# A change to a kernel

A Trainium2 kernel in raw Bass. Each change is traced through the code before it is run; then its result is given, and at the end why.

## The inputs

From the reference program:

~~~python
D_MODEL = 1024
BATCH = 1
SEQ = 512
DEPTH = 2
N_A = DEPTH // 2
N_B = DEPTH - N_A
PLE_DIM = 256
N_HEADS = 16
HEAD_DIM = 64
ROPE_DIM = 32
QK_DIM = HEAD_DIM + ROPE_DIM
Q_LORA = 384
KV_LORA = 256
MIX_WIDTH = N_HEADS * HEAD_DIM
MLA_IN = Q_LORA + KV_LORA + ROPE_DIM + MIX_WIDTH
SB_IN = 2 * MIX_WIDTH
ROPE_THETA = 10000.0
Q_BLOCK = 128
EPS = 1e-6
N_A_LAYERS = DEPTH // 2
N_B_LAYERS = DEPTH - N_A_LAYERS
CHUNK = 128
A_EXPAND = 2
A_WIDTH = A_EXPAND * D_MODEL
A_GROUPS = 16
A_GROUP_DIM = A_WIDTH // A_GROUPS
N_Q_HEADS = D_MODEL // HEAD_DIM
N_KV_HEADS = max(1, N_Q_HEADS // 8)
Q_PER_KV = N_Q_HEADS // N_KV_HEADS
B_WIDTH = N_Q_HEADS * HEAD_DIM
KV_WIDTH = N_KV_HEADS * HEAD_DIM
WINDOW = 128
EPS_2 = 1e-5
_drawn_inputs = setup_inputs
def setup_inputs(seed=0):
    out = dict(first_inputs(seed))
    for name, value in second_inputs(seed + 1).items():
        if name != "x":
            out[name + "_2"] = value
    return out
def setup_inputs(seed=0):
    import zlib
    import numpy as np
    out = dict(_drawn_inputs(seed))
    spreads = {}
    factors = {'mla_ln_g': 8.0,
     'mla_q_norm_g': 8.0,
     'mla_kv_norm_g': 8.0,
     'mla_q_head_g': 8.0,
     'mla_k_head_g': 8.0,
     'kv_ln_g': 8.0,
     'sb_ln_g': 8.0,
     'a_norm_g_2': 8.0,
     'a_ln_g_2': 31.36,
     'a_ln_b_2': 28.855,
     'a_bs_2': 8.0,
     'kv_norm_g_2': 23.258,
     'b_kv_2': 19.404,
     'b_norm_g_2': 21.512,
     'b_bq_2': 8.0,
     'b_sinks_2': 182.264,
     'final_norm_g_2': 20.359}
    for name, (base, spread) in spreads.items():
        noise = np.random.default_rng([zlib.crc32(name.encode()), seed]).standard_normal(out[name].shape)
        drawn = base * np.exp(spread * noise) if base else spread * noise
        out[name] = __import__('jax').numpy.asarray(drawn.astype(out[name].dtype))
    for name, factor in factors.items():
        out[name] = (out[name] * factor).astype(out[name].dtype)
    return out
~~~

## The kernel

This version passes the check below. Parts that the changes do not touch are left out, as marked.

~~~python
import numpy as np
from contextlib import ExitStack
import concourse.bass as bass
from concourse import mybir
F32 = mybir.dt.float32
F32R = mybir.dt.float32r
I32 = mybir.dt.int32
ALU = mybir.AluOpType
ACT = mybir.ActivationFunctionType
AX = mybir.AxisListType
P = 128
T = 512
MB = T // P
D = 1024
KD = D // P
HEADS = 16
PAIRS = HEADS // 2
HD = 64
ROPE = 32
QK = HD + ROPE
# ... lines 21 to 30 left out
KEY_COL = [0, 512, 896, 1152]
QRY_BANK = [(2, 0), (2, 128), (1, 0), (0, 0)]
QRY_COL = [0, 128, 384, 768]
TRI = 1280
PIECES = [([(1, 512, 384), (2, 896, 384)], 512, TRI), ([(0, 0, 512)], 0, 512)]
def constants():
# ... lines 37 to 56 left out
    at, cols = 0, {}
# ... lines 58 to 87 left out
def build(nc, ctx, ins, out, cols):
    sems = {}
    def S(name):
        if name not in sems:
            sems[name] = ctx.enter_context(nc.semaphore(name))
        return sems[name]
    base = 16512
    at = [base]
# ... lines 96 to 104 left out
    at[0] = (at[0] + 63) // 64 * 64
# ... lines 106 to 110 left out
    sg = keep("sg", [P, KD, T])
    tmp = [keep(f"tmp{s}", [P, T]) for s in range(2)]
    SGM = at[0]
    sgm = [keep(f"sgm{s}", [P, T]) for s in range(2)]
# ... lines 115 to 133 left out
    assert at[0] <= nc.sbuf_usable_end
    def put(name, shape, kb, dt=F32, of=None):
        off = (R2 if of is None else of) + int(kb * 1024)
        assert of is not None or off + int(np.prod(shape[1:])) * 4 <= R2 + R2_SIZE, name
        return nc.alloc_sbuf_tensor_at(name, shape, dt, offset=off)
    ps = [nc.alloc_psum_tensor(f"ps{b}", [P, T], F32) for b in range(8)]
# ... lines 140 to 142 left out
    masks = put("masks", [P, nmask], 12)
    p_tok = put("p_tok", [P, MB, PLE], 0, of=SGM)
    pTh, pTl = put("pTh", [P, 2, T], 52, F32R), put("pTl", [P, 2, T], 56, F32R)
    pe_out = [put("pe_out0", [P, KD, T], 0, of=SG), put("pe_out1", [P, KD, T], 32)]
    pTh0, pTl0 = put("pTh0", [P, 2, T], 36, F32R), put("pTl0", [P, 2, T], 40, F32R)
    cqh, cql = put("cqh", [P, 5, T], 0, F32R), put("cql", [P, 5, T], 10, F32R)
    q_tok = put("q_tok", [P, MB, HEADS * QK], 20)
    kv_tok = put("kv_tok", [P, PAIRS, MB, 4 * HD], 44)
    o_m = put("o_m", [P, PAIRS, 2 * T], 44, F32R)
# ... lines 152 to 163 stand in the diff
    head_g = put("head_g", [P, 2, QK], 76)
    rope_b = [put(f"rope_b{s}", [P, MB, ROPE], 84.5 + 0.5 * s) for s in range(2)]
    kT_sh = put("kT_sh", [P, KD, T], 32)
    v_sh = put("v_sh", [P, MB, D], 48)
    qT_sb = put("qT_sb", [P, KD, T], 64)
    k_both = [put(f"k_both{s}", [P, T], 12 + 2 * s, F32R) for s in range(2)]
    q_both = [put(f"q_both{s}", [P, T], 28 + 2 * s, F32R) for s in range(2)]
    q_low = [put("q_low", [P, T], 26, F32R), nc.alloc_sbuf_tensor_at("q_low1", [P, T], F32R, offset=SGM - 2048)]
    KQ = k_both, q_both, q_low
    k_both0 = [put(f"k_both0{s}", [P, T], 2 * s, F32R, of=SGM) for s in range(2)]
    q_both0 = [put(f"q_both0{s}", [P, T], 4 + 2 * s, F32R, of=SGM) for s in range(2)]
    q_low0 = [put("q_low0", [P, T], 8, F32R, of=SGM), q_low[1]]
    KQ0 = k_both0, q_both0, q_low0
    k_both1 = [put(f"k_both1{s}", [P, T], 25 + 2 * s, F32R, of=base) for s in range(2)]
    q_both1 = [put(f"q_both1{s}", [P, T], 32 + 32 * s, F32R) for s in range(2)]
    q_low1 = [put("q_low10", [P, T], 29, F32R, of=base), q_low[1]]
    KQ1 = k_both1, q_both1, q_low1
    def head_rows(s, other=False):
        return slice(HD * (s ^ other), HD * (s ^ other) + HD)
    v_pair2 = put("v_pair2", [P, MB, P], 10)
    sp = [put(f"sp{s}", [P, TRI], 5 * s) for s in range(2)]
    sp_h, sp_l = put("sp_h", [P, TRI], 16, F32R), put("sp_l", [P, TRI], 21, F32R)
    sp_0 = [put("sp_00", [P, TRI], 80), put("sp_01", [P, TRI], 0, of=base)]
    sp_h0 = [put(f"sp_h0{s}", [P, TRI], 5 + 10 * s, F32R, of=base) for s in range(2)]
    sp_l0 = [put(f"sp_l0{s}", [P, TRI], 10 + 10 * s, F32R, of=base) for s in range(2)]
# ... lines 189 to 229 left out
    q_ss, k_ss = little(HEADS, MB), little(HEADS, MB)
    mx, nb, ssum, rsum, esink = little(MB), little(MB), little(MB), little(MB), little(MB)
# ... lines 232 to 253 left out
    first_item, n_items = {}, 0
    for name, n in (("p0", 2), ("h_mla", 8), ("latent", 5), ("o_mla", 8), ("x0", 8), ("h_kv", 8), ("h_sb", 8), ("o_sb", 8),
                    ("p1", 2), ("x1", 8), ("h_g", 8), ("y", 16), ("h_bq", 8), ("h_bkv", 8), ("o_b", 8)):
        first_item[name] = n_items
# ... lines 258 to 299 left out
    lin, loads, n_groups = {}, [], 0
# ... lines 301 to 306 left out
        lin[L.name] = L
        L.load0, L.group0 = len(loads), n_groups
        L.read, L.read0 = read_by.get(L.name, (L.name + "_read", 0))
# ... lines 310 to 377 left out
    def _(pe):
# ... lines 379 to 382 left out
        def group(L, g, i=None, before={}):
            G = L.group0 + g
            for l, last in ((0, "o_read"), (1, "o2_read")):
                if G == lin[f"out{l}"].group0 + 1:
                    pe.wait_ge(S(last), HEADS)
# ... lines 388 to 393 left out
            if G == lin["b_out"].group0 + 1:
                pe.wait_ge(S("ow_read"), HEADS)
# ... lines 396 to 399 left out
            if G in norm_bank:
                pe.wait_ge(S("rstd_ok"), norm_bank[G])
            banks = ps[4 * (G % 2):4 * (G % 2) + 4]
            if G >= 2:
                pe.wait_ge(S(group_read[G - 2][0]), group_read[G - 2][1] + (0 if i is None else 8 * i))
# ... lines 405 to 412 left out
            for k in range(L.kt):
                r = L.load0 + g * L.lpg + k // 2
                if k % 2 == 0:
                    pe.wait_ge(S("lo_ready"), (r + 1) + (0 if i is None else 2 * L.lpg * i))
                pe.wait_ge(S("act_lo"), L.items[k] + 1)
# ... lines 418 to 449 left out
        def norm(r, G):
            bank = ps[4 * ((G + 1) % 2) + 3]
            def sums():
                pe.wait_ge(S(group_read[G - 1][0]), group_read[G - 1][1])
# ... lines 454 to 471 left out
        def x_columns(a, b):
            def do():
                if a == 0:
                    pe.wait_ge(S("gains_ok"), 2)
                    pe.wait_ge(S("act_lo"), 2)
# ... lines 477 to 512 left out
        def to_T(s, ring, sem, bank=6):
            for m in range(MB):
                t = pe.transpose(ps[bank][0:QK, m * P:(m + 1) * P], ring[s][:, m, :], ident)
            t.then_inc(S(sem), 1)
        def mla_q(h, s):
            pe.wait_ge(S("qk_ring"), 2 * h + 2)
            pe.wait_ge(S("kT_ok"), h)
            if h > 2:
                pe.wait_ge(S("o_read"), h - 2)
            to_T(s, q_ring, "qT_done")
        def mla_k(h, s):
            pe.wait_ge(S("qT_ok"), h + 1)
            to_T(s, k_ring, "kT_done")
        def mla_scores(h, s, first):
            pe.wait_ge(S("kT_ok"), h + 1)
            if not first:
                pe.wait_ge(S("exp_done"), MB * h)
            for j in reversed(range(MB)):
                b, c = QRY_BANK[j]
                n = (j + 1) * P
                pe.matmul(ps[b][:, c:c + n], qT[s][0:QK, j * P:(j + 1) * P], kT[s][0:QK, 0:n],
                          start=j != 0, stop=False, skip_group_check=True)
                pe.matmul(ps[b][:, c + j * P:c + n], ident_r[:, :], causal_r[:, :], start=False, stop=True, skip_group_check=True)\
# ... lines 536 to 543 stand in the diff
                    b, c = KEY_BANK[j]
# ... lines 545 to 560 stand in the diff
            mla_scores(h, s, first)
            if first:
                pe.wait_ge(S(group_read[G + 3][0]), group_read[G + 3][1])
            if not last:
                mla_q(h + 1, 1 - s)
            if i < PAIRS - 1:
                mla_gate_tile(lin["mla_gate1"], i, 7, 4 * s, 4 * s + 2)
            if not last:
                mla_k(h + 1, 1 - s)
# ... lines 570 to 576 stand in the diff
        def first_head():
            pe.wait_ge(S(group_read[G + 2][0]), group_read[G + 2][1])
            pe.wait_ge(S("masks_ok"), 5)
            pe.wait_ge(S("qk_ring"), 2)
            to_T(0, q_ring, "qT_done", 3)
            to_T(0, k_ring, "kT_done", 2)
        linear("kv_up", late={1: first_head})
        for h in range(HEADS):
            mla_step(h, h % 2, h // 2)
        def on_the_way(l):
            assert lin[f"out{l}"].group0 % 2 == 0
            def spatial_weights():
                pe.wait_ge(S("o2_read"), HEADS)
                pe.wait_ge(S("src_ready"), source(first_item["p1"] + 1))
                pe.wait_ge(S("ws_in"), 16)
                for g in range(GROUPS):
                    t = pe.transpose(ps[4 + g // 4][:, (g % 4) * P:(g % 4 + 1) * P], ws_tok[:, g, :], ident)
                    if g % 4 == 3:
# ... lines 595 to 602 stand in the diff
        linear("sh_v")
        linear("sb_gate")
        def sb_scores(s, kq):
            kb, qb, ql = kq[0][s], kq[1][s], kq[2][s]
            for j in reversed(range(MB)):
                b, c = KEY_BANK[j]
                n = T - j * P
                bank = ps[3 * s + b]
                kk, qq = slice(j * P, (j + 1) * P), slice(j * P, T)
                pe.matmul(bank[:, c:c + n], kb[:, kk], qb[:, qq], start=j != 2, stop=False, skip_group_check=True)
                pe.matmul(bank[:, c:c + n], kb[:, kk], ql[:, qq], start=False, stop=False, skip_group_check=True)
                t = pe.matmul(bank[:, c:c + P], ident_r[:, :], strict_r[:, :], start=False, stop=False, skip_group_check=True)
                if j < 2:
                    t.then_inc(S("z_done"), 1)
        def sb_tails(h, s, first=False):
            _, sp_h, sp_l = soft_parts(s, first)
            for j in reversed(range(MB)):
# ... lines 620 to 629 left out
        def sb_values(h, s, pair):
            pe.wait_ge(S("a_done"), h + 1)
            pe.wait_ge(S("v2_ok"), pair + 1)
# ... lines 633 to 638 left out
        def sb_step(h, s, pair, scores=True):
# ... lines 640 to 646 left out
        G = lin["sb_q"].group0
        assert G % 2 == 0
        def q_tile(j, a, b):
            L = lin["sb_q2"]
            r = L.load0 + j
            if a == 0:
                pe.wait_ge(S("lo_ready"), r + 1)
                if j < 2:
                    pe.wait_ge(S(group_read[G - 1][0]), group_read[G - 1][1])
# ... lines 656 to 694 left out
        def ws_sums():
            G = lin["g_v"].group0
            pe.wait_ge(S("ws_ok"), 4)
            pe.wait_ge(S(group_read[G][0]), group_read[G][1])
# ... lines 699 to 718 left out
        G = lin["b_q1"].group0
        assert G % 2 == 0
        def keys_and_q():
            pe.wait_ge(S(group_read[G - 1][0]), group_read[G - 1][1])
# ... lines 723 to 752 left out
        def win_values(h, s, e, first=False):
# ... lines 754 to 761 left out
        def win_q(i, bank=W_Q):
# ... lines 763 to 782 left out
        def win_step(h):
            i, s = h // 2, h % 2
            gate = i + 1 < PAIRS
# ... lines 786 to 813 left out
        pe.wait_ge(S("wexp_done"), HEADS)
        linear("b_out", before={1: lambda: win_values(HEADS - 1, 1, 1)})
        for k in range(KD):
            pe.wait_ge(S("fin_ready"), k + 1)
            if k % 4 == 0:
                G = lin["b_out"].group0 + k // 4
                pe.wait_ge(S(group_read[G][0]), group_read[G][1])
            if k == 5:
                for n, (sem, count, t) in enumerate((("acc_done", 7 * 4 + 6, acc), ("sq_done", 8 * 4 + 8, sq[1]))):
                    pe.wait_ge(S(sem), count)
                    for m in range(MB):
                        last = pe.matmul(result_bank(3, 1)[:, T - MB + m:T - MB + m + 1], t[:, m * P:(m + 1) * P], ones[:, 0:1],
                                         start=n == m == 0, stop=n == 1, skip_group_check=True)
                last.then_inc(S("norm_done"), 1)
# ... lines 828 to 832 left out
    def _(act):
        link = Chain(act, S("act_chain"))
# ... lines 835 to 839 left out
        def split(r, i=None):
# ... lines 841 to 847 left out
            act.activation(slab(w_hi[r % 2], L, nk, w), slab(stage[r % 4], L, nk, w), ACT.Copy).then_inc(S("hi_ready"), 1)
        def hi(s):
# ... lines 850 to 854 left out
            else:
                act.wait_ge(S("src_ready"), source(s))
                act.activation(h, src, ACT.Copy).then_inc(S("act_hi"), 1)
        def used(name):
            act.wait_ge(S("ring_used"), end_load(name))
        def group_done(L, g, i=None):
            act.wait_ge(S("ring_used"), L.load0 + (g + 1) * L.lpg + (0 if i is None else i * 2 * L.lpg))
        def linear(name, read=None, extra=(), first=None, further=False, near=False):
# ... lines 863 to 903 left out
        def silu_gate(L, g, n, bank):
            k = 4 * g + n
            act.wait_ge(S(L.read), k + 1)
            act.activation(sg[:, k, :], sg[:, k, :], ACT.Silu).then_inc(S("sg_ready"), 1)
        def copy_to(t):
            def read(L, g, n, bank):
                act.activation(chunk(t, 4 * g + n), bank[:, :], ACT.Copy).then_inc(S(L.read), 1)
# ... lines 911 to 929 left out
        for k in range(2):
            act.wait_ge(S("p_T"), k + 1)
            act.activation(pTh0[:, k, :], ps[4 + k][:, :], ACT.Copy).then_inc(S("act_hi"), 1)
# ... lines 933 to 944 left out
        def the_masks():
            act.wait_ge(S("masks_in"), 16)
            m0 = cols["neg_tri"][0]
            for t, name in ((neg_tri_r, "neg_tri"), (causal_r, "causal"), (strict_r, "strict_t"), (window_r, "window")):
                a, b = cols[name]
                act.activation(t[:, :], masks[:, a - m0:b - m0], ACT.Copy).then_inc(S("masks_ok"), 1)
            act.wait_ge(S("cst_in"), 16)
            act.activation(ident_r[:, :], ident, ACT.Copy).then_inc(S("masks_ok"), 1)
# ... lines 953 to 960 left out
        def latent_squares(rows):
            for m in rows:
                for (a, b), to in (((0, Q_LORA), lat_ss[:, m:m + 1]), ((Q_LORA, Q_LORA + KV_LORA), lat_ss[:, MB + m:MB + m + 1]),
                                   ((Q_LORA + KV_LORA, 672), kr_ss[:, m, :])):
                    last = act.activation(lat_sq[:, m, a:b], proj[:, m, a:b], ACT.Square, accum_out=to)
            last.then_inc(S("lat_sq"), 1)
# ... lines 967 to 974 left out
        act.activation(sgm[0][:, :], sgm[0][:, :], ACT.Silu).then_inc(S("sg_ready"), 1)
# ... lines 976 to 992 left out
        def k_squares(g):
            act.wait_ge(S("kv_up_read"), MB * (g + 1))
            step = lin["q_up"].n + g
            act.wait_ge(S("tok_red"), step)
            for a in range(2):
                t = act.activation(sq_tok[:, :, 2 * a * HD:2 * (a + 1) * HD].rearrange("p m (s d) -> p m s d", s=2),
                                   kv_tok[:, 2 * g + a, :, :].rearrange("p m (s c) -> p m s c", s=2)[:, :, :, 0:HD], ACT.Square)
            t.then_inc(S("tok_sq"), 1)
        act.wait_ge(S("kr_ok"), 1)
        linear("q_up", q_read)
        def head_T(h, s, sem, to, g, ok, bank=6):
            act.wait_ge(S(sem), h + 1)
            if not (isinstance(h, int) and h < 2):
                act.wait_ge(S("s_done"), MB * (h - 1))
            act.activation(to[s][0:QK, :], ps[bank][0:QK, :], ACT.Identity, scale=gain(g, 0, QK)).then_inc(S(ok), 1)
        def first_head():
            head_T(0, 0, "qT_done", qT, "q", "qT_ok", 3)
            head_T(0, 0, "kT_done", kT, "k", "kT_ok", 2)
        linear("kv_up", kv_read, [nothing, lambda: act.preload_act_table_set("exp_and_others"), nothing, first_head], near=True)
        def probs(h, s, first=False, between=None):
            if not first:
                act.wait_ge(S("pT_done"), h)
            for r, j in enumerate(reversed(range(MB))):
                if r == (1 if first else 2) and between:
                    between()
                act.wait_ge(S("nb_done"), MB * h + (r + 1 if j > 1 else MB))
                b, c = QRY_BANK[j]
                n = (j + 1) * P
# ... lines 1021 to 1031 stand in the diff
        def mla_tanh(j):
# ... lines 1033 to 1064 stand in the diff
            return read
        def sigmoid(l, r, after):
            def read(L, g, n, bank):
                k = 4 * g + n
                if k >= 2:
                    act.wait_ge(S("x_new"), 8 * r + k - 1)
                act.activation(sgm[k % 2][:, :], bank[:, :], ACT.Sigmoid).then_inc(S(L.read), 1)
                if k:
                    hi(first_item[after] + k - 1)
                    square(r, k - 1)
            return read
        def rest_of_layer(l, r, after):
# ... lines 1077 to 1079 left out
            linear(f"gate{l}", sigmoid(l, r, after), further=True)
# ... lines 1081 to 1091 left out
        def soft(h, s, first=False):
            z = soft_parts(s, first)[0]
            done = []
# ... lines 1095 to 1101 left out
            for p, (_, a, b) in enumerate(PIECES):
                link.wait(done[p])
                done[p] = link.mark(act.activation(z[:, a:b], z[:, a:b], ACT.Exp, scale=-1.0))
            for p, (_, a, b) in enumerate(PIECES):
                link.wait(done[p])
                act.activation(z[:, a:b], z[:, a:b], ACT.Ln, bias=1.0).then_inc(S("soft_done"), 1)
        def weights(h, s, first=False):
# ... lines 1109 to 1114 left out
        def sb_values(i, first=False):
# ... lines 1116 to 1118 left out
            act.activation(v_pair2[:, :, :], vs, ACT.Copy).then_inc(S("v2_ok"), 1)
        def q_twice(pair, s, kq):
            q = qT_sb[head_rows(s), pair, :] if isinstance(pair, int) else qT_sb[head_rows(s), bass.ds(pair, 1), :]
            act.activation(kq[1][s][head_rows(s, True), :], q, ACT.Copy).then_inc(S("q_twice"), 1)
        def sb_pair(i, first=False, second_last=False, last=False):
# ... lines 1124 to 1150 left out
        soft(0, 0, first=True)
        split_to(lin["sb_q2"].load0 + 3)
        soft(1, 1, first=True)
# ... lines 1154 to 1157 left out
        sb_pair(0, first=True)
# ... lines 1159 to 1171 left out
        def g_silu(L, g, n, bank):
            if n % 2 == 0:
                return
            for m in (n - 1, n):
                act.wait_ge(S(L.read), 4 * g + (L.read0 + m + 1))
                act.activation(sgm[m % 2][:, :], sgm[m % 2][:, :], ACT.Silu).then_inc(S("gs_ready"), 1)
            for m in (n - 1, n):
                act.wait_ge(S("src_ready"), 4 * g + (m + source(first_item["y"])))
                act.activation(chunk(yh, 4 * g + m), tmp[m % 2][:, :], ACT.Copy).then_inc(S("act_hi"), 1)
# ... lines 1181 to 1189 left out
        with act.Fori(0, GROUPS // 4) as i:
            for s in range(4):
                g = 4 * i + s
                act.wait_ge(S("sv_free"), g + 1)
                act.activation(v_ring[s][:, :, :], v_g[:, bass.ds(g, 1), :, :], ACT.Copy).then_inc(S("vr_ok"), 1)
        act.preload_act_table_set("silu_and_others")
        linear("g_g", g_silu, further=True)
        def x_square(r, after=None):
            def read(L, g, n, bank):
# ... lines 1199 to 1202 left out
                if not after:
                    act.activation(sg[:, k, :], xT[:, k, :], ACT.Identity, scale=gain("final", k)).then_inc(S("fin_ready"), 1)
# ... lines 1205 to 1208 left out
        def win_q(i, bank=W_Q):
# ... lines 1210 to 1212 left out
            act.activation(q_hi[i % 2][0][:, :], ps[bank][:, :], ACT.Copy, scale=HD ** -0.5).then_inc(S("bq_hi"), 1)
# ... lines 1214 to 1223 left out
        def win_probs_T(h, s):
# ... lines 1225 to 1229 left out
            act.activation(flat[:, T:T + 384], ps[W_PROBS + 1][:, 0:384], ACT.Copy).then_inc(S("pwT_ok"), 1)
        def gate_tanh(j):
            act.wait_ge(S("b_gate_read"), j + 1)
            if j > 1:
                act.wait_ge(S("sg_ready"), 2 * PAIRS + j - 1)
            act.activation(sgm[j % 2][:, :], sg[:, j, :], ACT.Tanh).then_inc(S("tanh_ok"), 1)
# ... lines 1236 to 1248 left out
        def keys_and_q():
            for e in range(2):
                act.wait_ge(S("k2_T"), e + 1)
                for s in range(2):
                    act.activation(k_hl[s][:, e, :], ps[W_SCORES[1] + e][:, :], ACT.Copy).then_inc(S("k2_hi"), 1)
            win_q(0, bank=W_SCORES[0] + 1)
        linear("b_q1", None, [nothing, nothing, keys_and_q, lambda: act.preload_act_table_set("exp_and_others")], near=True)
        win_q(1, bank=W_PROBS)
# ... lines 1257 to 1269 left out
    def _(dve):
        link = Chain(dve, S("dve_chain"))
# ... lines 1272 to 1276 left out
        def split(r, i=None):
# ... lines 1278 to 1280 left out
            dve.wait_ge(S("hi_ready"), r + 1 + (0 if i is None else 8 * i))
            dve.tensor_tensor(slab(w_lo[r % 2], L, nk, w), slab(stage[r % 4], L, nk, w), slab(w_hi[r % 2], L, nk, w), ALU.subtract)\
               .then_inc(S("lo_ready"), 1)
        def lo(s):
# ... lines 1285 to 1287 left out
            if name in ROUND:
                dve.scalar_tensor_tensor(l, xT[:, k, :], gain(name, k), h, ALU.mult, ALU.subtract).then_inc(S("act_lo"), 1)
            else:
                dve.tensor_tensor(l, src, h, ALU.subtract).then_inc(S("act_lo"), 1)
        def tmp_free(name, k):
            if first_item[name] + k >= 2:
                dve.wait_ge(S("act_lo"), first_item[name] + max(k - 1, 0))
        def group_done(L, g, i=None):
            dve.wait_ge(S("ring_used"), L.load0 + (g + 1) * L.lpg + (0 if i is None else i * 2 * L.lpg))
        def linear(name, read=None, extra=(), then=None, first=None, further=False, near=False):
            L, extra = lin[name], list(extra)
            def reads(g, banks, i=None):
                if read:
                    if L.load0 + (g + 1) * L.lpg < len(loads):
                        group_done(L, g, i)
                    at = g if i is None else g + 2 * i
# ... lines 1304 to 1336 left out
        def add_square(r, k):
# ... lines 1338 to 1342 left out
            dve.tensor_tensor(acc[:, :], sq[0][:, :] if k == 1 else acc[:, :], sq[k % 2][:, :], ALU.add).then_inc(S("acc_done"), 1)
        def mean_square(r, eps, sums):
            dve.wait_ge(S("norm_done"), r + 1)
            dve.tensor_scalar(nrm, sums, 1.0 / D, eps, ALU.mult, ALU.add).then_inc(S("nrm_in"), 1)
# ... lines 1347 to 1389 left out
        def extra_input(l):
            def make(k):
# ... lines 1392 to 1394 left out
                dve.tensor_copy(tmp[s % 2][:, :], ps[4 + k][:, :]).then_inc(S("src_ready"), 1)
            return make
        for k in range(2):
            dve.wait_ge(S("act_hi"), k + 1)
            dve.tensor_tensor(pTl0[:, k, :], ps[4 + k][:, :], pTh0[:, k, :], ALU.subtract).then_inc(S("act_lo"), 1)
            split_to(k)
        linear("proj0", None, [lambda: stream("h_mla", 0, 4, take_x), lambda: stream("h_mla", 4, KD, take_x)])
        def angles():
# ... lines 1403 to 1417 left out
            dve.tensor_scalar(turns, turns, float(np.pi / 2), None, ALU.add).then_inc(S("angles"), 2)
# ... lines 1419 to 1445 left out
        def latent(k):
# ... lines 1447 to 1449 left out
            dve.tensor_scalar(tmp[s % 2][:, :], ps[lat_bank(k)][:, :], gain("latent", k), None, ALU.mult).then_inc(S("src_ready"), 1)
# ... lines 1451 to 1457 left out
        dve.tensor_tensor(sgm[0][:, :], ps[3][:, :], rstd[:, :], ALU.mult).then_inc(S("mla_gate0_read"), 1)
# ... lines 1459 to 1463 left out
        def head_sums(ss, n, name, later=()):
            def read(L, g, m, bank):
                if m < MB - 1 or g in later:
                    return
                step = g + (0 if name == "q" else lin["q_up"].n) + 1
                to = ss[:, 4 * g:4 * g + 4, :]
                dve.wait_ge(S("tok_sq"), step)
                dve.tensor_reduce(to.rearrange("p h m -> p m h"), sq_tok[:, :, 0:n].rearrange("p m (h d) -> p m h d", h=4),
                                  AX.X, ALU.add).then_inc(S("tok_red"), 1)
                dve.wait_ge(S("tok_red"), step)
                if name == "q":
                    dve.tensor_scalar(to, to, 1e-6 * QK, None, ALU.add).then_inc(S("q_ss_in"), 1)
                else:
                    link(dve.tensor_tensor(to, to, kr_ss.rearrange("p m o -> p o m").to_broadcast([P, 4, MB]), ALU.add))
                    dve.tensor_scalar(to, to, 1.0 / QK, 1e-6, ALU.mult, ALU.add).then_inc(S("k_ss_in"), 1)
            return read
        linear("q_up", head_sums(q_ss, 4 * QK, "q"))
        G = lin["kv_up"].n - 1
        linear("kv_up", head_sums(k_ss, 4 * HD, "k", (G,)), near=True)
        dve.wait_ge(S("q_ss_ok"), 4)
        def maxima(h):
            def scaled(j, n):
                link.wait(n)
                scale = q_ss[:, h, j:j + 1] if isinstance(h, int) else q_ss[:, bass.ds(h, 1), j]
                dve.scalar_tensor_tensor(nb[:, j:j + 1], mx[:, j:j + 1], -1.0, scale, ALU.mult, ALU.mult).then_inc(S("nb_done"), 1)
            last = None
            for r, j in enumerate(reversed(range(MB))):
                b, c = QRY_BANK[j]
                dve.wait_ge(S("s_done"), MB * h + (r + 1 if j > 1 else MB))
                n = link.mark(dve.tensor_reduce(mx[:, j:j + 1], ps[b][:, c:c + (j + 1) * P], AX.X, ALU.max))
                if last:
                    scaled(*last)
# ... lines 1496 to 1517 stand in the diff
            dve.tensor_tensor(chunk(l, pair), tmp[0][:, :], chunk(h, pair), ALU.subtract).then_inc(S("act_lo"), 1)
# ... lines 1519 to 1552 stand in the diff
                k = 4 * g + n
                dve.tensor_tensor(xT[:, k, :], xT[:, k, :], bank[:, :], ALU.add).then_inc(S("src_ready"), 1)
                if 0 < k < 4:
                    lo(first_item[f"x{l}"] + k - 1)
            return read
        def add_gated(r, after):
            def read(L, g, n, bank):
                k = 4 * g + n
                dve.wait_ge(S(L.read), L.read0 + k + 1)
                dve.wait_ge(S(f"proj{r - 1}_read"), k + 1)
                link(dve.tensor_tensor(sgm[k % 2][:, :], sgm[k % 2][:, :], pe_out[r - 1][:, k, :], ALU.mult))
                dve.tensor_tensor(xT[:, k, :], xT[:, k, :], sgm[k % 2][:, :], ALU.add).then_inc(S("x_new"), 1)
# ... lines 1565 to 1568 left out
        def rest_of_layer(l, r, after, meanwhile=nothing):
# ... lines 1570 to 1574 left out
            linear(f"gate{l}", add_gated(r, after), further=True)
# ... lines 1576 to 1586 left out
        def soft(h, s, first=False):
            z, sp_h, sp_l = soft_parts(s, first)
            for p, (parts_, a, b) in enumerate(PIECES):
# ... lines 1590 to 1596 left out
                dve.tensor_tensor(sp_l[:, a:b], z[:, a:b], sp_h[:, a:b], ALU.subtract).then_inc(S("sp_done"), 1)
# ... lines 1598 to 1614 left out
        soft(0, 0, first=True)
        split_to(lin["sb_q2"].load0 + 3)
        soft(1, 1, first=True)
        q_read(2)
        q_read(3)
        dve.wait_ge(S("sg_ready"), 16)
# ... lines 1621 to 1639 left out
        def ws_bias():
            G = lin["g_v"].group0
# ... lines 1642 to 1648 left out
            dve.tensor_tensor(bs_all[:, :, :], bs_all[:, :, :], ws_b[:, :, :], ALU.add).then_inc(S("ws_bias"), 1)
        linear("g_v", v_stats, [nothing, nothing, norm(2, 1e-5, "g_v")] + [nothing] * 4 + [ws_bias])
        def v_moments():
# ... lines 1652 to 1657 left out
            dve.tensor_scalar(bn_rs, bn_mv[:, :, 1], 1e-5, None, ALU.add).then_inc(S("bn_in"), 1)
# ... lines 1659 to 1661 left out
        def two_gated(g, n):
            ks = [4 * g + n, 4 * g + n + 1]
            for s, k in enumerate(ks):
                dve.wait_ge(S("gs_ready"), k + 1)
                dve.tensor_tensor(chunk(ug, k), chunk(ug, k), sgm[s][:, :], ALU.mult).then_inc(S("sgm_free"), 1)
            for s, k in enumerate(ks):
                dve.wait_ge(S("sgm_free"), k + 3)
                dve.wait_ge(S("act_lo"), k + (first_item["y"] - 1))
                dve.tensor_tensor(tmp[s][:, :], chunk(ug, k), v_g[:, k, :, :] if isinstance(k, int) else v_g[:, bass.ds(k, 1), :, :],
                                  ALU.mult).then_inc(S("src_ready"), 1)
            for s, k in enumerate(ks):
                dve.wait_ge(S("act_hi"), k + (first_item["y"] + 1))
                dve.tensor_tensor(chunk(yl, k), tmp[s][:, :], chunk(yh, k), ALU.subtract).then_inc(S("act_lo"), 1)
# ... lines 1675 to 1686 left out
        def add_x(r, after=None):
            def read(L, g, n, bank):
# ... lines 1689 to 1691 left out
                dve.tensor_tensor(xT[:, k, :], xT[:, k, :], bank[:, :], ALU.add).then_inc(S("x_new"), 1)
# ... lines 1693 to 1701 left out
        def q_rows(L, g, n, bank):
            c = L.groups[g][0]
            dve.scalar_tensor_tensor(bq_tok[:, c // P:c // P + 4, n, :], bank[:, :].rearrange("p (i d) -> p i d", i=4), nrm[:, n:n + 1],
                                     bq_all[:, c:c + T].rearrange("p (i d) -> p i d", i=4), ALU.mult, ALU.add).then_inc(S(L.read), 1)
# ... lines 1706 to 1725 left out
        def keys_lo():
            for e in range(2):
                dve.wait_ge(S("k2_hi"), 2 * e + 2)
                for s in range(2):
                    rows = head_rows(s, True)
                    dve.tensor_tensor(k_hl[s][rows, e, :], ps[W_SCORES[1] + e][rows, :], k_hl[1 - s][rows, e, :], ALU.subtract)\
                       .then_inc(S("k2_lo"), 1)
        def win_q_lo(i, bank=W_Q):
# ... lines 1734 to 1738 left out
        def gate_read(j):
            dve.wait_ge(S("ring_used"), lin["b_gate"].load0 + j + 1)
            dve.scalar_tensor_tensor(sg[:, j, :], ps[W_Q][:, :], 0.5, rstd[:, :], ALU.mult, ALU.mult).then_inc(S("b_gate_read"), 1)
        def win_out(h):
            i = h // 2
            dve.wait_ge(S("sg_ready"), 2 * PAIRS + i + 1)
# ... lines 1745 to 1791 left out
    def _(pool):
        link = Chain(pool, S("pool_chain"))
# ... lines 1794 to 1802 left out
        for k in range(1, KD):
# ... lines 1804 to 1806 left out
            pool.tensor_tensor(acc[:, :], sq[0][:, :] if k == 1 else acc[:, :], sq[k % 2][:, :], ALU.add).then_inc(S("acc_done"), 1)
# ... lines 1808 to 1811 left out
        def rotate(to, src, w, s, add_sem):
            pool.tensor_tensor(to, src, rope[:, w, :, :], ALU.mult)
            pool.tensor_tensor(rope_b[s][:, :, 0:16], src[:, :, 16:32], rope[:, w + 1, :, 0:16], ALU.mult)
            link(pool.tensor_tensor(rope_b[s][:, :, 16:32], src[:, :, 0:16], rope[:, w + 1, :, 16:32], ALU.mult))
            pool.tensor_tensor(to, to, rope_b[s][:, :, :], ALU.add).then_inc(S(add_sem), 1)
# ... lines 1817 to 1820 left out
        def head_root(ss, name, g):
            root(ss[:, 4 * g:4 * g + 4, :].rearrange("p h m -> p (h m)"), 4 * MB, name + "_in", g + 1, name + "_ok")
        for g in range(4):
            head_root(q_ss, "q_ss", g)
        head_root(k_ss, "k_ss", 0)
        pool.wait_ge(S("kr_ok"), 1)
        pool.wait_ge(S("k_ss_ok"), 1)
        def mla_head(h, s, pair, first=False):
            if not first:
                pool.wait_ge(S("kT_done"), h - 1)
            one = isinstance(h, int)
            q = q_tok[:, :, h * QK:(h + 1) * QK] if one else q_tok[:, :, bass.ds(h * QK, QK)]
            k = (kv_tok[:, pair:pair + 1, :, :] if one else kv_tok[:, bass.ds(pair, 1), :, :])[:, :, :, 2 * HD * s:2 * HD * s + HD]
            k = k.rearrange("p o m d -> p (o m) d")
            r = k_ss[:, h, :] if one else k_ss[:, bass.ds(h, 1), :]
            r = r.rearrange("p (m o) -> p m o", o=1) if one else r.rearrange("p o m -> p m o")
            pool.tensor_copy(q_ring[s][:, :, 0:HD], q[:, :, 0:HD])
            rotate(q_ring[s][:, :, HD:QK], q[:, :, HD:QK], 0, s, "qk_ring")
# ... lines 1839 to 1861 stand in the diff
            kb, qb, ql = kq[0][s], kq[1][s], kq[2][s]
            def of_pair(t, cs=slice(0, T)):
                return t[head_rows(s), pair, cs] if isinstance(pair, int) else t[head_rows(s), bass.ds(pair, 1), cs]
            for t, h in ((kT_sh, kb), (qT_sb, qb)):
                last = pool.tensor_copy(h[head_rows(s), :], of_pair(t))
            link(last)
            for t, h, l in ((kT_sh, kb, kb[head_rows(s, True), :]), (qT_sb, qb, ql[head_rows(s), :])):
                for c in (T // 2, 0):
                    cs = slice(c, c + T // 2)
                    last = pool.tensor_tensor(l[:, cs], of_pair(t, cs), h[head_rows(s), cs], ALU.subtract)
            last.then_inc(S("kq_ok"), 1)
        pool.wait_ge(S("sh_k_read"), 8)
        def no_low(t, s):
            link(pool.memset(t[head_rows(s, True), :].bitcast(F32), 0.0))
# ... lines 1876 to 1896 left out
        pool.wait_ge(S("kq_ok"), HEADS)
        pool.wait_ge(S("q_twice"), HEADS)
        pool.dma_start(ws_tok[:, :, :], ins["a_ws_2"][0].rearrange("g t s -> t g s")).then_inc(S("ws_in"), 16)
        pool.wait_ge(S("o2_read"), HEADS)
# ... lines 1901 to 1923 left out
        def win_rotate(i):
# ... lines 1925 to 1927 left out
            pool.tensor_tensor(bqr[:, :, :], bqr[:, :, :], bq_t[:, :, :], ALU.add).then_inc(S("bq_ok"), 1)
            pool.wait_ge(S("bq_ok"), i + 1)
        def win_q_twice(i):
# ... lines 1931 to 1937 left out
            pool.tensor_copy(both[0][head_rows(1), :], both[0][head_rows(0), :]).then_inc(S("bq_dup"), 1)
            pool.wait_ge(S("bq_dup"), i + 1)
        def gate_silu(j):
            pool.wait_ge(S("tanh_ok"), j + 1)
            link(pool.tensor_scalar(sgm[j % 2][:, :], sgm[j % 2][:, :], 1.0, None, ALU.add))
            pool.tensor_tensor(sg[:, j, :], sgm[j % 2][:, :], sg[:, j, :], ALU.mult).then_inc(S("sg_ready"), 1)
        def win_o_lo(i):
            pool.wait_ge(S("act_hi"), i + (first_item["o_b"] + 1))
            pool.wait_ge(S("bq_ok"), i + 1)
            pool.tensor_tensor(o_bl[:, i, :], tmp[i % 2][:, :], o_bh[:, i, :], ALU.subtract).then_inc(S("act_lo"), 1)
            pool.wait_ge(S("act_lo"), i + (first_item["o_b"] + 1))
# ... lines 1949 to 1955 left out
        for half in range(2):
            pool.tensor_tensor(k_dup[:, :, :, half * HD:(half + 1) * HD], r, t, ALU.add).then_inc(S("k_dup"), 1)
# ... lines 1958 to 1963 left out
        for s in range(2):
            pool.tensor_copy(k_hz[s][head_rows(s), :, :], k_hl[s][head_rows(s), :, :]).then_inc(S("k2_z"), 1)
# ... lines 1966 to 2004 left out
~~~

## The check

Each version is built for the chip and then run in the instruction-level simulator with its race detector on. The run must end, and the outputs must be finite and agree with the reference within bounds. A version can fail by a data race, a semaphore race, a deadlock, NaN or inf, wrong values, a read of memory that it has not written, or a refusal by the build. The simulator fills memory that was never written with NaN and refuses most reads of bytes that still belong to an earlier tile.

## Change 1, to the kernel above

~~~diff
--- before.py
+++ after.py
@@ -152,12 +152,14 @@
     o_mh, o_ml = o_m[:, :, 0:T], o_m[:, :, T:2 * T]
     proj = put("proj", [P, MB, 672], 20)
     pr = put("pr", [P, TRI], 0)
-    prT = put("prT", [P, TRI], 5)
+    prT_h, prT_l = put("prT_h", [P, TRI], 5, F32R), put("prT_l", [P, TRI], 4, F32R, of=SGM)
     lat_sq = put("lat_sq", [P, MB, 672], 56)
     sq_tok = put("sq_tok", [P, MB, 4 * QK], 4, of=SGM)
     qT = [put(f"qT{s}", [P, T], 10 + 2 * s) for s in range(2)]
     kT = [put(f"kT{s}", [P, T], 14 + 2 * s) for s in range(2)]
-    v_pair = put("v_pair", [P, MB, P], 18)
+    q_tok_r = put("q_tok_r", [P, MB, HEADS * QK], 20, F32R)
+    v_hl = [put("v_hl0", [P, MB, P], 18, F32R), q_tok_r[:, :, 0:P]]
+    o_part = q_tok[:, :, 2 * QK:2 * QK + P]
     q_ring = [put(f"q_ring{s}", [P, MB, QK], 76 + 1.5 * s) for s in range(2)]
     k_ring = [put(f"k_ring{s}", [P, MB, QK], 79 + 1.5 * s) for s in range(2)]
     rope = put("rope", [P, 5, MB, ROPE], 82)
@@ -536,8 +538,8 @@
                     .then_inc(S("s_done"), 1)
         def mla_probs_T(h, first):
             if not first:
-                pe.wait_ge(S("pT_a"), h)
-                pe.wait_ge(S("pT_b"), h)
+                pe.wait_ge(S("pT_a"), 3 * h)
+                pe.wait_ge(S("pT_b"), 3 * h)
             for n, q in enumerate(reversed(range(MB))):
                 pe.wait_ge(S("p_ready"), MB * h + (n + 1))
                 for j in range(q + 1):
@@ -545,16 +547,18 @@
                     t = pe.transpose(ps[3 + b][:, c + (q - j) * P:c + (q - j + 1) * P],
                                      pr[:, QRY_COL[q] + j * P:QRY_COL[q] + (j + 1) * P], ident)
             t.then_inc(S("pT_done"), 1)
-        def mla_values(h, pair, first):
-            pe.wait_ge(S("pT_a"), h + 1)
-            pe.wait_ge(S("pT_b"), h + 1)
-            pe.wait_ge(S("v_ok"), pair + 1)
+        def mla_values(h, first):
+            pe.wait_ge(S("pT_a"), 3 * h + 3)
+            pe.wait_ge(S("pT_b"), 3 * h + 3)
+            pe.wait_ge(S("v_ok"), h + 1)
+            pe.wait_ge(S("v_lo"), h + 1)
             pe.wait_ge(S("kT_ok"), min(h + 3, HEADS))
             if not first:
                 pe.wait_ge(S("o_read"), h)
             for j in range(MB):
-                t = pe.matmul(ps[6][:, j * P:T], v_pair[:, j, :], prT[:, KEY_COL[j]:KEY_COL[j] + T - j * P],
-                              start=j == 0, stop=j == MB - 1, skip_group_check=True)
+                at = slice(KEY_COL[j], KEY_COL[j] + T - j * P)
+                pe.matmul(ps[6][:, j * P:T], v_hl[h % 2][:, j, :], prT_h[:, at], start=j == 0, stop=False, skip_group_check=True)
+                t = pe.matmul(ps[6][:, j * P:T], v_hl[h % 2][:, j, :], prT_l[:, at], start=False, stop=j == MB - 1, skip_group_check=True)
             t.then_inc(S("o_done"), 1)
         def mla_step(h, s, i):
             first, last = h == 0, h == HEADS - 1
@@ -570,7 +574,7 @@
             if i < PAIRS - 1:
                 mla_gate_tile(lin["mla_gate1"], i, 7, 4 * s + 2, 4 * s + 4)
             if not first:
-                mla_values(h - 1, (h - 1) // 2, h == 1)
+                mla_values(h - 1, h == 1)
             mla_probs_T(h, first)
         G = lin["kv_up"].group0
         assert G % 2 == 0
@@ -595,8 +599,9 @@
                         t.then_inc(S("ws_T"), 1)
             if l:
                 return {2: extra_inputs(1), 6: spatial_weights}
-            return {1: lambda: mla_values(HEADS - 1, PAIRS - 1, False)}
-        pe.wait_ge(S("pT_a"), HEADS)
+            return {1: lambda: mla_values(HEADS - 1, False)}
+        pe.wait_ge(S("pT_a"), 3 * HEADS)
+        pe.wait_ge(S("pT_b"), 3 * HEADS)
         linear("out0", before=on_the_way(0))
         linear("gate0")
         linear("sh_k", 1)
@@ -1021,11 +1026,12 @@
                 scale = q_ss[:, h, j:j + 1] if isinstance(h, int) else q_ss[:, bass.ds(h, 1), j]
                 act.activation(pr[:, QRY_COL[j]:QRY_COL[j] + n], ps[b][:, c:c + n], ACT.Exp, bias=nb[:, j:j + 1],
                                scale=scale, accum_out=ssum[:, j:j + 1]).then_inc(S("exp_done"), 1)
-        def probs_T(h, first=False):
+        def probs_T(h):
             act.wait_ge(S("pT_done"), h + 1)
-            if not first:
+            if h:
                 act.wait_ge(S("o_done"), h)
-            act.activation(prT[:, 0:T], ps[3][:, :], ACT.Copy).then_inc(S("pT_a"), 1)
+            for b, (c, n) in enumerate(((0, T), (T, 384), (896, 384))):
+                act.activation(prT_h[:, c:c + n], ps[3 + b][:, 0:n], ACT.Copy).then_inc(S("pT_a"), 1)
         def o_hi(pair, buf, sem, name, t=tmp[0]):
             act.wait_ge(S(sem), 2 * pair + 2)
             act.activation(chunk(buf, pair), t[:, :], ACT.Copy).then_inc(S("act_hi"), 1)
@@ -1033,32 +1039,49 @@
             act.wait_ge(S("mla_gate1_read"), j)
             act.wait_ge(S("sg_ready"), j)
             act.activation(tmp[1][:, :], sgm[j % 2][:, :], ACT.Tanh).then_inc(S("mla_tanh"), 1)
-        def mla_pair(i):
-            a, b = 2 * i, 2 * i + 1
-            first, last = i == 0, i == PAIRS - 1
-            probs(a, 0, first, lambda: head_T(b, 1, "qT_done", qT, "q", "qT_ok"))
-            head_T(b, 1, "kT_done", kT, "k", "kT_ok")
-            if not last:
+        def mla_v(h):
+            i, s = h // 2, h % 2
+            if h > 1:
+                act.wait_ge(S("o_done"), h - 1)
+            else:
+                act.wait_ge(S("qk_ring"), 4)
+            act.activation(v_hl[s][:, :, head_rows(s)], kv_tok[:, i, :, 2 * HD * s + HD:2 * HD * (s + 1)], ACT.Copy).then_inc(S("v_ok"), 1)
+        def mla_part(h):
+            act.wait_ge(S("o_done"), h + 1)
+            if h > 1:
+                act.wait_ge(S("o_gated"), h - 1)
+            else:
+                act.wait_ge(S("qk_ring"), 8)
+            s = h % 2
+            act.activation(o_part[head_rows(s), :, :], ps[6][head_rows(s, True), :].rearrange("p (m t) -> p m t", m=MB), ACT.Copy)\
+               .then_inc(S("o_part"), 1)
+        def mla_step(h):
+            i, s = h // 2, h % 2
+            more = h < HEADS - 1
+            if h:
+                probs_T(h - 1)
+            probs(h, s, h == 0, (lambda: head_T(h + 1, 1 - s, "qT_done", qT, "q", "qT_ok")) if more else None)
+            if more:
+                head_T(h + 1, 1 - s, "kT_done", kT, "k", "kT_ok")
+            if h == 0:
+                k_squares(lin["kv_up"].n - 1)
+                mla_v(0)
+            if s == 0 and i < PAIRS - 1:
                 split_to(lin["mla_gate1"].load0 + i + 1)
-            if not first:
+            if s == 0 and i:
                 mla_tanh(i)
-                act.wait_ge(S("o_done"), a)
-            act.activation(v_pair[:, :, :].rearrange("p m (s d) -> p m s d", s=2),
-                           kv_tok[:, i, :, :].rearrange("p m (s c) -> p m s c", s=2)[:, :, :, HD:2 * HD], ACT.Copy)\
-               .then_inc(S("v_ok"), 1)
-            probs_T(a, first)
-            if first:
-                k_squares(lin["kv_up"].n - 1)
-            else:
-                o_hi(i - 1, o_mh, "o_read", "o_mla")
-            probs(b, 1, between=None if last else lambda: head_T(a + 2, 0, "qT_done", qT, "q", "qT_ok"))
-            if not last:
-                head_T(a + 2, 0, "kT_done", kT, "k", "kT_ok")
-            probs_T(b)
-        for i in range(PAIRS):
-            mla_pair(i)
+            if s and i:
+                o_hi(i - 1, o_mh, "o_gated", "o_mla")
+            if h:
+                mla_part(h - 1)
+            if more:
+                mla_v(h + 1)
+        for h in range(HEADS):
+            mla_step(h)
+        probs_T(HEADS - 1)
         split_to(lin["out0"].load0 + 1)
-        o_hi(PAIRS - 1, o_mh, "o_read", "o_mla")
+        mla_part(HEADS - 1)
+        o_hi(PAIRS - 1, o_mh, "o_gated", "o_mla")
         def x_hi(l):
             def read(L, g, n, bank):
                 hi(first_item[f"x{l}"] + 4 * g + n)
@@ -1496,22 +1519,22 @@
                 last = (j, n)
             scaled(*last)
         def normalize(h):
-            for r, j in enumerate(reversed(range(MB))):
-                dve.wait_ge(S("exp_done"), MB * h + (r + 1))
-                link(dve.reciprocal(rsum[:, j:j + 1], ssum[:, j:j + 1]))
+            dve.wait_ge(S("exp_done"), MB * h + MB)
+            link(dve.reciprocal(rsum, ssum))
+            for j in reversed(range(MB)):
                 at = slice(QRY_COL[j], QRY_COL[j] + (j + 1) * P)
                 dve.tensor_scalar(pr[:, at], pr[:, at], rsum[:, j:j + 1], None, ALU.mult).then_inc(S("p_ready"), 1)
-        def probs_T(h, first=False):
-            dve.wait_ge(S("pT_done"), h + 1)
-            if not first:
+        def probs_T(h):
+            if h:
                 dve.wait_ge(S("o_done"), h)
-            dve.tensor_copy(prT[:, T:T + 384], ps[4][:, 0:384])
-            dve.tensor_copy(prT[:, T + 384:TRI], ps[5][:, 0:384]).then_inc(S("pT_b"), 1)
-        def o_gate(h, s, pair, bank, done, read, name, t=tmp[0], lag=0, gate=None):
+            for b, (c, n) in enumerate(((0, T), (T, 384), (896, 384))):
+                dve.wait_ge(S("pT_a"), 3 * h + (b + 1))
+                dve.tensor_tensor(prT_l[:, c:c + n], ps[3 + b][:, 0:n], prT_h[:, c:c + n], ALU.subtract).then_inc(S("pT_b"), 1)
+        def o_gate(h, s, pair, bank, done, read, name, t=tmp[0], lag=0):
             dve.wait_ge(S(done), h + 1)
             dve.wait_ge(S("act_lo"), pair + (first_item[name] - lag))
             rows = slice(HD * s, HD * s + HD)
-            g = gate[rows, :] if gate is not None else sg[rows, pair, :] if isinstance(pair, int) else sg[rows, bass.ds(pair, 1), :]
+            g = sg[rows, pair, :] if isinstance(pair, int) else sg[rows, bass.ds(pair, 1), :]
             dve.tensor_tensor(t[rows, :], bank[rows, :], g, ALU.mult).then_inc(S(read), 1)
         def o_lo(pair, h, l, name):
             dve.wait_ge(S("act_hi"), pair + (first_item[name] + 1))
@@ -1519,34 +1542,32 @@
         def mla_gate_read(j):
             dve.wait_ge(S("ring_used"), lin["mla_gate1"].load0 + j)
             dve.scalar_tensor_tensor(sgm[j % 2][:, :], ps[7][:, :], 0.5, rstd[:, :], ALU.mult, ALU.mult).then_inc(S("mla_gate1_read"), 1)
-        def mla_out(h):
-            i = h // 2
-            dve.wait_ge(S("sg_ready"), i + 1)
-            o_gate(h, h % 2, i, ps[6], "o_done", "o_read", "o_mla", gate=sgm[i % 2])
-        def mla_pair(i):
-            a, b = 2 * i, 2 * i + 1
-            first, last = i == 0, i == PAIRS - 1
-            maxima(a)
-            normalize(a)
-            if not last:
+        def mla_sum(h):
+            rows = head_rows(h % 2)
+            dve.wait_ge(S("o_part"), h + 1)
+            dve.tensor_tensor(o_part[rows, :, :], ps[6][rows, :].rearrange("p (m t) -> p m t", m=MB), o_part[rows, :, :], ALU.add)\
+               .then_inc(S("o_read"), 1)
+        def mla_step(h):
+            i, s = h // 2, h % 2
+            maxima(h)
+            if h:
+                probs_T(h - 1)
+            normalize(h)
+            if h == 0:
+                head_sums(k_ss, 4 * HD, "k")(lin["kv_up"], G, MB - 1, None)
+            if s == 0 and i < PAIRS - 1:
                 split_to(lin["mla_gate1"].load0 + i + 1)
-            if not first:
-                mla_out(a - 1)
-            probs_T(a, first)
-            maxima(b)
-            if first:
-                head_sums(k_ss, 4 * HD, "k")(lin["kv_up"], G, MB - 1, None)
-            else:
+            if s and i < PAIRS - 1:
+                mla_gate_read(i + 1)
+            if s and i:
                 o_lo(i - 1, o_mh, o_ml, "o_mla")
-            normalize(b)
-            if not last:
-                mla_gate_read(i + 1)
-            mla_out(a)
-            probs_T(b)
-        for i in range(PAIRS):
-            mla_pair(i)
+            if h:
+                mla_sum(h - 1)
+        for h in range(HEADS):
+            mla_step(h)
+        probs_T(HEADS - 1)
         split_to(lin["out0"].load0 + 1)
-        mla_out(HEADS - 1)
+        mla_sum(HEADS - 1)
         o_lo(PAIRS - 1, o_mh, o_ml, "o_mla")
         def add_out(l):
             def read(L, g, n, bank):
@@ -1839,23 +1860,45 @@
             pool.tensor_tensor(k_ring[s][:, :, 0:HD], k, r.to_broadcast([P, MB, HD]), ALU.mult)
             pool.tensor_tensor(k_ring[s][:, :, HD:QK], rope[:, 4, :, :], r.to_broadcast([P, MB, ROPE]), ALU.mult)\
                 .then_inc(S("qk_ring"), 1)
-        for s in range(2):
-            mla_head(s, s, 0, first=True)
-        head_root(k_ss, "k_ss", 1)
-        for s in range(2):
-            mla_head(2 + s, s, 1)
-        for g in range(2, 4):
-            head_root(k_ss, "k_ss", g)
-        pool.wait_ge(S("k_ss_ok"), 4)
         def mla_silu(j):
             pool.wait_ge(S("mla_tanh"), j)
             link(pool.tensor_scalar(tmp[1][:, :], tmp[1][:, :], 1.0, None, ALU.add))
             pool.tensor_tensor(sgm[j % 2][:, :], tmp[1][:, :], sgm[j % 2][:, :], ALU.mult).then_inc(S("sg_ready"), 1)
-        for i in range(2, PAIRS):
-            mla_head(2 * i, 0, i)
-            mla_silu(i - 1)
-            mla_head(2 * i + 1, 1, i)
-        mla_silu(PAIRS - 1)
+            pool.wait_ge(S("sg_ready"), j + 1)
+        def v_low(h):
+            i, s = h // 2, h % 2
+            pool.wait_ge(S("v_ok"), h + 1)
+            pool.tensor_tensor(v_hl[s][:, :, head_rows(s, True)], kv_tok[:, i, :, 2 * HD * s + HD:2 * HD * (s + 1)],
+                               v_hl[s][:, :, head_rows(s)], ALU.subtract).then_inc(S("v_lo"), 1)
+            pool.wait_ge(S("v_lo"), h + 1)
+        def mla_gated(h):
+            i, s = h // 2, h % 2
+            pool.wait_ge(S("o_read"), h + 1)
+            pool.wait_ge(S("sg_ready"), i + 1)
+            pool.wait_ge(S("act_lo"), i + first_item["o_mla"])
+            pool.tensor_tensor(tmp[0][head_rows(s), :].rearrange("p (m t) -> p m t", m=MB), o_part[head_rows(s), :, :],
+                               sgm[i % 2][head_rows(s), :].rearrange("p (m t) -> p m t", m=MB), ALU.mult).then_inc(S("o_gated"), 1)
+            pool.wait_ge(S("o_gated"), h + 1)
+        for s in range(2):
+            mla_head(s, s, 0, first=True)
+        head_root(k_ss, "k_ss", 1)
+        mla_head(2, 0, 1)
+        v_low(0)
+        mla_head(3, 1, 1)
+        for g in range(2, 4):
+            head_root(k_ss, "k_ss", g)
+        pool.wait_ge(S("k_ss_ok"), 4)
+        pool.wait_ge(S("qk_ring"), 8)
+        for h in range(1, HEADS + 2):
+            if h > 1:
+                mla_gated(h - 2)
+            if h < HEADS:
+                v_low(h)
+            if h % 2 == 0 and 0 < h < HEADS:
+                mla_silu(h // 2)
+            if h + 3 < HEADS:
+                mla_head(h + 3, (h + 3) % 2, (h + 3) // 2)
+                pool.wait_ge(S("qk_ring"), 2 * h + 8)
         root(nrm, MB, "nrm_in", 2, "nrm_ok")
         pool.wait_ge(S("x_new"), 16)
         def kq_parts(pair, s, kq):
~~~

### Trace

1. Hunks in order.
- Buffers: `prT` becomes `prT_h` (R2+5 KiB) and `prT_l` (SGM+4 KiB). `v_pair` becomes `v_hl`, whose slot 1 lies on `q_tok` columns 0:128. `o_part` lies on `q_tok` columns 192:320.
- PE: `pT_a`/`pT_b` count 3 per head, `mla_values` waits per head on `v_ok` and `v_lo` and runs two matmuls per block into bank 6, and a `pT_b` wait is added before `out0`.
- ACT: `probs_T` copies three banks, `mla_v` and `mla_part` are new, and the pair loop becomes `mla_step`.
- DVE: `normalize` takes one reciprocal, `probs_T` subtracts, `mla_out` goes, `mla_sum` comes, `o_gate` loses `gate`, and the loop is reordered.
- Pool: `v_low` and `mla_gated` are new, and the loop is reordered.

2. Aliases. `prT_l` spans SGM+4 to SGM+9 KiB, inside `sq_tok` (SGM+4 to +10). Is `sq_tok` still live? Its last reader is DVE `head_sums(...)` in step 0, behind `tok_sq`. DVE first writes `prT_l` in step 1, after `head_sums` has itself waited for its reduce's `tok_red`. KQ0 uses these bytes only after `pool.wait_ge(S("sh_k_read"), 8)`. Closed.
 `v_hl[1]` covers `q_tok` columns of heads 0 and 1, which Pool reads in `mla_head(0)` and `mla_head(1)`; `mla_v(1)` waits `qk_ring` 4, two per head. `o_part` covers heads 2 and 3; `mla_part(0)` and `mla_part(1)` wait `qk_ring` 8. Closed.

3. Values. For h=1, s=1, `mla_v` fills columns 64:128 of `v_hl[1]` with the high part and `v_low` fills 0:64 with the remainder. The two matmuls give (high V)·(ph+pl) on partitions 64:128 and (low V)·(ph+pl) on 0:64. `mla_part` moves the low product from bank 6 partitions 0:64 to `o_part` rows 64:128, and `mla_sum` adds bank 6 rows 64:128. The result is complete. Only the first matmul (j=0, high, 512 columns) starts the group, so nothing clears a partial sum. Pool touches only SBUF, and `mla_sum` has one PSUM input, as the Trainium skill's PSUM page requires.

4. Bank order. ACT copies bank 3+b and increments `pT_a`; DVE waits `3 * h + (b + 1)` and then reads that bank. ACT may be in bank 4 while DVE is in bank 3, which are different banks. PE overwrites for head h only after both reach 3h. In bank 6, `mla_values(0)` follows `kT_ok` 3, ACT reads after `o_done` 1, DVE after `o_part` 1, and `mla_q(3)` waits `o_read` 1. Closed.

5. Deadlock, first trips. Pool does heads 0 and 1, then `mla_head(2)` after `kT_done` 1, then `v_low(0)` after `v_ok` 1 (ACT step 0, needing `qk_ring` 4), then `mla_head(3)` after `kT_done` 2, from PE step 0. PE step 1 needs `qk_ring` 6 and `v_lo` 1; both come. `mla_part(0)` needs `qk_ring` 8, which head 3 gives.
 Middle, i=3: ACT step 7 `o_hi(2)` waits `o_gated` 6, which Pool gives at h=7 by `mla_gated(5)`, needing `o_read` 6 from DVE step 6. `v_low(6)` at Pool h=6 needs `v_ok` 7 from ACT step 5. `mla_head(9)` at h=6 needs `kT_done` 8, which PE step 6 gives by `mla_k(7)`.
 Last: Pool h=17 runs `mla_gated(15)`, and `o_hi(7)` waits `o_gated` 16. `pT_a` and `pT_b` end at 48, as PE awaits. No cycle in the printed lines.

6. `v_hl` reuse: `mla_v(h)` waits `o_done` h-1, so `mla_values(h-2)` is finished. `o_part` reuse: `mla_part(h)` waits `o_gated` h-1, so `mla_gated(h-2)` has read the same rows. `tmp[0]`: `mla_gated` waits `act_lo` for i items, so `o_lo(i-1)` is done. All closed.

7. `sgm` reuse. Before, DVE both wrote `sgm[j % 2]` in `mla_gate_read` and read it in `mla_out`, with its own `link` waits in `maxima(b)` and `normalize(b)` in between, and these held the order. Now Pool reads it:
 `sgm[i % 2][head_rows(s), :]...` in `mla_gated`.
 DVE still writes it: `dve.scalar_tensor_tensor(sgm[j % 2][:, :], ps[7][:, :], ...)`, whose only own wait is `ring_used`.
 Does something stop DVE step 3 (i=1, `mla_gate_read(2)`, writes `sgm[0]`) from overtaking Pool `mla_gated(0)` and `mla_gated(1)`, which read `sgm[0]` at Pool h=2 and h=3?

8. What DVE has learned of Pool by that line:
- `maxima(3)` waits `s_done`. The scores of head 3 need `kT_ok` 4, hence `mla_head(3)`, which precedes the Pool loop.
- `probs_T(2)` waits `o_done` 2 and `pT_a` 9. `mla_values(1)` needs `v_lo` 2, from Pool h=1.
- `normalize(3)` waits `exp_done` 16. ACT `probs(3)` includes `head_T(4)`, whose `mla_q(4)` needs `qk_ring` 10, head 4, from Pool h=1.
- `ring_used` rises with the gate tile. Its second half in PE step 3 is traced before `mla_values(2)`, the first PE wait on `v_lo` 3 (Pool h=2). The body of `mla_gate_tile` is left out; the diff does not change it, and `o_gated` is introduced by this diff.
- ACT: `mla_part(1)` in step 2 needs only `qk_ring` 8. `mla_tanh(1)` in step 2 waits `sg_ready` 1, the initial increment.

9. The first wait covering `mla_gated(1)` is `o_hi(0, ..., "o_gated")`, with `o_gated` 2, in ACT step 3 after `probs(3)` and `head_T`. DVE meets its result only in `o_lo(0)`, through `act_hi`. In DVE's `mla_step`, though, `mla_gate_read(i + 1)` stands before `o_lo(i - 1, ...)`. The covering wait therefore comes after the write.
 Pool's side does not close it either: `mla_gated(1)` waits `o_read` 2, given by DVE at the end of step 2, just before step 3. Pool's read and DVE's write of `sgm[0]` follow in parallel. The pattern repeats for i=2 to 6. For i=0, `mla_gate_read(1)` writes `sgm[1]`, which no `mla_gated` has yet read.

10. Later places: `mla_tanh(j)` overwrites `tmp[1]` after `sg_ready` j, which follows Pool's silu of j-1. `mla_silu(j)` works after `mla_tanh` j, itself after the gate write. After the loop, `o_lo(7)` orders `sgm` before the next phase. No further fault.

11. Weighing: the arithmetic and counts hold and no cycle appears. One pair of accesses is unordered on the printed lines: DVE's write of `sgm[0]` in `mla_gate_read(2)` against Pool's read in `mla_gated(1)`, and `mla_gated(0)` too. The Trainium skill's overview says that engines run in parallel and are ordered only through semaphores. Wrong values are possible where the overwrite really overtakes, but the race comes first. The remaining doubt is a wait inside the unseen gate tile. The forecast is a data race in SBUF.

Verdict before the run: it fails with a data race (chance of passing: 14 in 100).

### Result

The version failed with a data race.

~~~text
RaceCondition: Single-core race (core 0)
WRITE(sgm0_63) without proper synchronization with prior op READ(sgm0_63) which is Pool instruction #66, but this WRITE is only synchronized with Pool instructions through #65.
Prior Instruction I-12263 :  PL TensorTensor wait:S[act_lo]>=15 out=[dt.float32@tmp0_61_set:[[512, 64], [1, 512]]] in=[dt.float32@q_tok_96_set+192:[[6144, 64], [1536, 4], [1, 128]], dt.float32@sgm0_63_set:[[512, 64], [1, 512]]] op=AluOpType.mult  update:S[o_gated]++1
Current Instruction I-10033 : DVE TensorScalarPtr wait:S[ring_used]>=25 out=[dt.float32@sgm0_63_set:[[512, 128], [1, 512]]] in=[dt.float32@ps7_set:[[512, 128], [1, 512]], 0.5, dt.float32@rstd_68_set:[[512, 128], [1, 512]]] op0=AluOpType.mult reverse0=False op1=AluOpType.mult reverse1=False apply_transpose=False is_tensor_scalar_addr=False is_scalar_tensor_tensor=True is_tensor_tensor_scan=False negate_second_output=False  update:S[mla_gate1_read]++1
~~~

## Trying a fix

Step 7 of the trace found this fault. Pool instruction #66, I-12263, reads `sgm0_63` on 64 partitions from its start, with `act_lo` 15: `mla_gated(0)`. DVE I-10033 is the unordered write by `mla_gate_read(2)`, with `ring_used` 25. The write needs the pair's `o_gated` count.

~~~diff
--- before.py
+++ after.py
@@ -1541,4 +1541,6 @@
             dve.tensor_tensor(chunk(l, pair), tmp[0][:, :], chunk(h, pair), ALU.subtract).then_inc(S("act_lo"), 1)
         def mla_gate_read(j):
+            if j > 1:
+                dve.wait_ge(S("o_gated"), 2 * j - 2)
             dve.wait_ge(S("ring_used"), lin["mla_gate1"].load0 + j)
             dve.scalar_tensor_tensor(sgm[j % 2][:, :], ps[7][:, :], 0.5, rstd[:, :], ALU.mult, ALU.mult).then_inc(S("mla_gate1_read"), 1)
~~~

Gate j reuses the buffer of gate j-2, whose last reader `mla_gated(2 * j - 3)` raises `o_gated` to `2 * j - 2`. For j=2, Pool gives that at h=3 from `o_read` 2, posted in DVE step 2; earlier Pool work needs nothing later from DVE. The same holds through j=7. The risks are a cycle through the unseen gate tile and a second race that the first one hid. Chance of passing: 82 in 100.

The patched version passed the check.

The run confirms that the added wait removes the race and opens no cycle or second race that the check sees; the patched version was not run on a chip. It cures the fault: both Pool readers of the old gate finish before DVE refills it. DVE gives up overlapping that refill with them. Moving the `mla_gate_read(i + 1)` lines below `o_lo(i - 1, ...)` would likely also order it, through `act_hi`; that was not tried.

## Why change 1 failed

The rule that engines are ordered only by semaphores is in the Trainium skill's overview. In the kernel before the change, `mla_out` and `mla_gate_read` were both on DVE, with `mla_out(a - 1)` ahead of `mla_gate_read(i + 1)` and DVE's own `link` waits between them. A chip is exposed too: an early overwrite would gate head 0 with the wrong tile. Not run on a chip.

The trace in hindsight. The forecast was right. Steps 7 to 9 decided it, and they hold: the reader moved from DVE to Pool, and the covering `o_gated` wait came after the write. Step 8 rested partly on the left-out body of `mla_gate_tile`; the message settles that doubt. Step 9 gave most room to `mla_gated(1)`, while the message names `mla_gated(0)`, which the trace also listed. The patched version passed, which supports the closures of steps 2 to 6 in the simulator only.

To carry over. When a change moves a buffer's reader to another engine while its writer stays, check that each overwrite of bytes it has read is ordered after that read, by a wait on the new reader's count or by a chain of waits through other engines; a wait placed after the overwrite does not help.
